# A change to a kernel

A Trainium2 kernel in raw Bass. Each change is traced through the code before it is run; then its result is given, and at the end why.

## The inputs

From the reference program:

~~~python
D_MODEL = 1024
BATCH = 1
SEQ = 512
DEPTH = 2
DEC_BATCH = 1
DEC_SEQ = 64
PAST_LEN = 1024
CHUNK = 64
N_A = DEPTH // 2
N_B = DEPTH - N_A
GROUP = 16
N_GROUPS = D_MODEL // GROUP
P_STATE = 64
HEAD_DIM = 64
V_DIM = 2 * HEAD_DIM
N_HEADS = D_MODEL // V_DIM
D_FF = ((8 * D_MODEL // 3 + 127) // 128) * 128
ROPE_THETA = 10000.0
Q_BLOCK = 128
ALPHA = (2 * DEPTH) ** 0.25
BETA = (8 * DEPTH) ** -0.25
LN_EPS = 1e-5
RMS_EPS = 1e-5
kernel_name = 'yoco_s5_diffattn_streaming_step'
~~~

The reference program's inputs, by name, type and shape:

~~~text
x_prompt: float32 [1, 512, 1024]
x_sample: float32 [1, 64, 1024]
cache_k: float32 [1, 1024, 8, 2, 64]
cache_v: float32 [1, 1024, 8, 128]
state_ssm_re: float32 [1, 1, 64, 64]
state_ssm_im: float32 [1, 1, 64, 64]
ln_g: float32 [2, 3, 1024]
ln_b: float32 [2, 3, 1024]
ffn_w_in: float32 [2, 2, 1024, 5632]
ffn_w_out: float32 [2, 2, 2816, 1024]
ssm_a_re: float32 [1, 64, 64]
ssm_a_im: float32 [1, 64, 64]
ssm_log_dt: float32 [1, 64]
ssm_b_re: float32 [1, 64, 64, 16]
ssm_b_im: float32 [1, 64, 64, 16]
ssm_c_re: float32 [1, 64, 16, 64]
ssm_c_im: float32 [1, 64, 16, 64]
ssm_d: float32 [1, 1024]
ssm_w_glu: float32 [1, 1024, 2048]
attn_w_q: float32 [1, 1024, 1024]
attn_w_kv: float32 [1024, 2048]
attn_lam: float32 [1, 4, 64]
attn_subln_g: float32 [1, 128]
attn_w_o: float32 [1, 1024, 1024]
~~~

## The kernel

This version passes the check below. Parts that the changes do not touch are left out, as marked.

~~~python
import math
from contextlib import ExitStack
import numpy as np
import concourse.bass as bass
from concourse import mybir
F32 = mybir.dt.float32
F32R = mybir.dt.float32r
I32 = mybir.dt.int32
ALU = mybir.AluOpType
ACT = mybir.ActivationFunctionType
AX = mybir.AxisListType
P = 128
D = 1024
DT = D // P
SEQ, DEC, PAST = 512, 64, 1024
T = SEQ + DEC
DEPTH = 2
FF = ((8 * D // 3 + 127) // 128) * 128
FT = FF // P
CHUNK = 64
HD, NH = 64, 8
GROUPS, GC, PS = 64, 16, 64
NPAIR = GROUPS // 2
ALPHA = (2 * DEPTH) ** 0.25
LN_EPS = RMS_EPS = 1e-5
SCALE = HD ** -0.5
TT = [(i * P, min(P, T - i * P)) for i in range(5)]
CS = (slice(0, 2 * P), slice(2 * P, T))
NT = (2 * P, T - 2 * P)
NMAX = max(NT)
TILES_OF = ((0, 1), (2, 3, 4))
BLK = 4
GB = 16
NGRP = (NT[0] // (BLK * GB), NT[1] // (BLK * GB))
NBLK = (NT[0] // BLK, NT[1] // BLK)
LEVELS = 4
PARTS = (8, 7, 7)
KMAX = 8
RAWS, WS, PSS = 4, 3, 4
FIRST, ROWS = {}, []
def _stage(key, count, k):
    FIRST[key] = len(ROWS)
    ROWS.extend([k] * count)
def _ffn(f, h, parts=(0, 1, 2), held=False):
    for p in parts:
        _stage(("in", f, h, p), 2 * PARTS[p], DT)
        if not (held and p == parts[-1]):
            _stage(("out", f, h, p), DT, PARTS[p])
_ffn(0, 0)
_ffn(0, 1, held=True)
_stage(("glu", 0), 2 * DT, DT)
# ... lines 52 to 61 stand in the diff
for _h in range(2):
    _stage(("o", _h), DT, DT)
for _h in range(2):
    _ffn(3, _h)
N_TILES = len(ROWS)
HID = {}
for _f in range(4):
    for _h in range(2):
        for _p in range(len(PARTS)):
            HID[_f, _h, _p] = (2 * _f + _h) * FT + sum(PARTS[:_p])
X_IN, X_GELU, X_LN1, X_LN2, X_LN3, X_ATT, X_LN4 = (8 * i for i in range(7))
X_OF_FFN = (X_IN, X_LN1, X_LN2, X_LN4)
LN_TURN = {(0, 0): 0, (1, 0): 1, (0, 1): 2, (2, 0): 3, (1, 1): 4, (2, 1): 5}
for _l in range(3, 6):
    for _h in range(2):
        LN_TURN[_l, _h] = 2 * _l + _h
LN_OF_FFN = (0, 2, 3, 5)
TWO_PI_1 = 6.28125
TWO_PI_2 = float(np.float32(2 * math.pi - TWO_PI_1))
TWO_PI_3 = float(2 * math.pi - TWO_PI_1 - TWO_PI_2)
LN2_1 = 0.693359375
LN2_2 = math.log(2) - LN2_1
ROUND = 1.5 * 2.0 ** 23
LAM_INIT = 0.8 - 0.6 * math.exp(-0.3 * 1)
def wait(eng, sem, value):
    if value > 0:
        eng.wait_ge(sem, value)
def chained(*works):
    for work in works:
        yield from work
def together(*works):
    going = list(works)
    while going:
        going = [work for work in going if next(work, work) is not work]
        if going:
            yield
def paced(work, steps):
    for _ in range(steps):
        next(work, None)
        yield
    assert next(work, work) is work, "more steps than its place has"
def packed(work, room):
    used = 0
    for size in work:
        used += size
        if used >= room:
            used -= room
            yield
def idle(steps):
    for _ in range(steps):
        yield
def step(beside):
    if beside is not None:
        next(beside, None)
def finish(beside):
    if beside is not None:
        for _ in beside:
            pass
def build(nc, x_prompt, x_sample, cache_k, cache_v, state_re, state_im, ln_g, ln_b, w_in, w_out,
          a_re, a_im, log_dt, b_re, b_im, c_re, c_im, ssm_d, w_glu, w_q, w_kv, attn_lam, subln_g,
          w_o, rope_cos, rope_sin,
          y_prompt, y_sample, p_re, p_im, p_k, p_v, s_re, s_im, s_k, s_v):
    ctx = ExitStack()
    with ctx:
        def sem(name):
            return ctx.enter_context(nc.semaphore(name))
        start = (nc.sbuf_base + 31) // 32 * 32
        room = nc.sbuf_usable_end - start - 64
        ctx.enter_context(nc.sbuf_tensor("slab", [P, room], mybir.dt.uint8))
        class Map:
            def __init__(self, at):
                self.at = at
            def __call__(self, name, shape, dt=F32):
                size = 4 * int(np.prod(shape[1:]))
                t = nc.alloc_sbuf_tensor_at(name, shape, dt, offset=self.at)
                self.at += (size + 31) // 32 * 32
                assert self.at <= start + room, (name, self.at - start, room)
                return t
        keep = Map(start)
        r = keep("r", [P, DT, T])
# ... lines 142 to 147 left out
        wh = [keep(f"wh{s}", [P, KMAX, P], F32R) for s in range(WS)]
        wl = [keep(f"wl{s}", [P, KMAX, P], F32R) for s in range(WS)]
# ... lines 150 to 173 left out
        xtok = [gm("xtok0", [P, D]), gm("xtok1", [P, D])]
# ... lines 175 to 196 left out
        xtok += [gm(f"xtok{i}", [P, D]) for i in TILES_OF[1]]
# ... lines 198 to 214 left out
        kT = km("kT", [P, NH, T])
        vt_at = km.at
        vtok = km("vtok", [P, 5, D])
# ... lines 218 to 221 left out
        ktok = [vm(f"ktok{s}", [P, D]) for s in range(2)]
# ... lines 223 to 231 left out
        otok = Map(h_at)("otok", [P, 5, D])
# ... lines 233 to 241 left out
        sqs = Map(kt_at)("sqs", [DEC, D])
        xa = Map(vt_at)
        pTS = [xa(f"pTS{s}", [P, (PAST // P + 1) * P]) for s in range(2)]
        assert xa.at <= vt_at + 4 * 4 * D
# ... lines 246 to 248 left out
        sqb = [otx(f"sqb{s}", [P, D]) for s in range(2)]
        assert otx.at <= ln_end
        ym = Map(free_at)
        ytok = [ym(f"ytok{i}", [P, D]) for i in range(5)]
        ps = ctx.enter_context(nc.psum_tensor("tile_ps", [P, PSS, 512], F32))
# ... lines 254 to 262 left out
        drained = [sem(f"drained{s}") for s in range(PSS)]
# ... lines 264 to 288 left out
        s_out = sem("stored")
# ... lines 290 to 292 left out
        kv_v = w_kv.rearrange("(k p) c -> p k c", p=P)
# ... lines 294 to 303 left out
        def sp_in(sp, f, h, p):
            n, f0 = FIRST["in", f, h, p], sum(PARTS[:p])
# ... lines 306 to 308 left out
        def sp_out(sp, f, h, p):
            n, f0 = FIRST["out", f, h, p], sum(PARTS[:p])
            for d in range(DT):
                sp_tile(sp, n + d, w_out_v[f // 2, f % 2][:, f0:f0 + PARTS[p]], d * P)
        def sp_ffn(sp, f, h, held=False):
# ... lines 314 to 317 left out
        def sp_plain(sp, key, view, count, after=None):
            for i in range(count):
                sp_tile(sp, FIRST[key] + i, view, i * P)
                if after is not None and i == 6:
                    after(sp)
        def sp_glu(sp, h):
            for i in range(DT):
                n = FIRST["glu", h] + 2 * i
                sp_tile(sp, n, glu_v, i * P + D)
                sp_tile(sp, n + 1, glu_v, i * P)
        def act_hi(act, n):
            if n < N_TILES:
                k = ROWS[n]
                act.wait_ge(w_loaded[n % RAWS], 16 * (n // RAWS) + 16)
                wait(act, tile_done, n - WS + 1)
                nc.scalar.copy(wh[n % WS][:, 0:k, :], raw[n % RAWS][:, 0:k, :]).then_inc(w_hi, 1)
        def dve_lo(dve, n):
            if n < N_TILES:
                k = ROWS[n]
                dve.wait_ge(w_hi, n + 1)
                nc.vector.tensor_tensor(wl[n % WS][:, 0:k, :], raw[n % RAWS][:, 0:k, :],
                                        wh[n % WS][:, 0:k, :].bitcast(F32), ALU.subtract).then_inc(w_lo, 1)
        def act_drained(act, n):
            if n:
                act.wait_ge(drained[(n - 1) % PSS], (n - 1) // PSS + 1)
        def pe_tile(pe, n, h, hi, lo, ready=None, have=0):
            pe.wait_ge(w_lo, n + 1)
            wait(pe, drained[n % PSS], n // PSS)
            o, w = ps[:, n % PSS, 0:NT[h]], n % WS
# ... lines 347 to 354 left out
        def bank(n, h):
            return ps[:, n % PSS, 0:NT[h]]
        def pe_plain(pe, key, h, count, have, beside=None):
            for i in range(count):
                pe_tile(pe, FIRST[key] + i, h, xh[h], xl[h], None if i else x_ready[h], have)
                step(beside)
        def pe_in(pe, f, h, p, beside=None):
            for i in range(2 * PARTS[p]):
                pe_tile(pe, FIRST["in", f, h, p] + i, h, xh[h], xl[h], None if i or p else x_ready[h], X_OF_FFN[f])
                step(beside)
        def pe_out(pe, f, h, p, beside=None):
            for d in range(DT):
                pe_tile(pe, FIRST["out", f, h, p] + d, h, hh, hl, None if d else hl_ready, HID[f, h, p])
                step(beside)
        def act_in(act, f, h, p, beside=None):
            N = NT[h]
            for i in range(PARTS[p]):
                n = FIRST["in", f, h, p] + 2 * i
                act.wait_ge(tile_done, n + 1)
                act_drained(act, n)
                nc.scalar.activation(sil[:, 0:N], bank(n, h), ACT.Silu).then_inc(drained[n % PSS], 1)
                act_hi(act, n + WS)
                step(beside)
                act_hi(act, n + 1 + WS)
                act.wait_ge(drained[(n + 1) % PSS], (n + 1) // PSS + 1)
                nc.scalar.copy(hh[:, i, 0:N], hf[:, 0:N]).then_inc(hh_ready, 1)
                step(beside)
        def act_out(act, f, h, p, beside=None):
            act_prepare(act, ("out", f, h, p), DT, beside)
        def act_prepare(act, key, count, beside):
            for i in range(count):
                act_hi(act, FIRST[key] + i + WS)
                step(beside)
        def dve_in(dve, f, h, p, beside=None):
            N = NT[h]
            for i in range(PARTS[p]):
                n = FIRST["in", f, h, p] + 2 * i
                dve_lo(dve, n + WS)
                step(beside)
                dve.wait_ge(tile_done, n + 2)
                dve.wait_ge(drained[n % PSS], n // PSS + 1)
                wait(dve, hl_ready, HID[f, h, p] + i)
                nc.vector.scalar_tensor_tensor(out=hf[:, 0:N], in0=sil[:, 0:N], scalar=0.5, in1=bank(n + 1, h),
                                               op0=ALU.mult, op1=ALU.mult).then_inc(drained[(n + 1) % PSS], 1)
                dve_lo(dve, n + 1 + WS)
                step(beside)
        def dve_out(dve, f, h, p, beside=None):
            dve_add(dve, ("out", f, h, p), h, 1.0 if p else ALPHA, beside)
        def dve_add(dve, key, h, alpha, beside=None):
            for d in range(DT):
                n = FIRST[key] + d
                dve.wait_ge(tile_done, n + 1)
                nc.vector.scalar_tensor_tensor(out=r[:, d, CS[h]], in0=r[:, d, CS[h]], scalar=alpha, in1=bank(n, h),
                                               op0=ALU.mult, op1=ALU.add).then_inc(drained[n % PSS], 1)
                dve_lo(dve, n + WS)
# ... lines 410 to 420 left out
        def pool_in(pool, f, h, p, beside=None):
# ... lines 422 to 430 left out
        def pool_out(pool, f, h, p, beside=None):
            for d in range(DT):
                if p == len(PARTS) - 1:
                    n = FIRST["out", f, h, p] + d
                    pool_sum(pool, LN_OF_FFN[f], h, d, drained[n % PSS], n // PSS + 1)
# ... lines 436 to 457 left out
        def act_ln(act, ln, h, split=None):
# ... lines 459 to 469 left out
            nc.scalar.activation(cb[:, 0:N], misc[:, 3, 0:N], ACT.Copy, scale=1.0 / D).then_inc(ln_mean, 1)
# ... lines 471 to 477 left out
            nc.scalar.activation(rstd[:, 0:N], misc[:, 3, 0:N], ACT.Sqrt, scale=1.0 / D,
# ... lines 479 to 607 left out
        def dve_setup(dve):
# ... lines 609 to 612 left out
            for d in range(0, DT, 2):
# ... lines 614 to 616 left out
                if d < 2:
                    dve_lo(dve, 0)
            dve_lo(dve, 1)
            dve_lo(dve, 2)
# ... lines 621 to 1139 left out
        def act_states(act):
# ... lines 1141 to 1144 left out
            for k, dst in enumerate((p_re, p_im, s_re, s_im)):
                act.dma_start(dst[0, 0].rearrange("(a b) p -> a (b p)", b=2), strow[:, k, :]).then_inc(s_out, 16)
# ... lines 1147 to 1200 left out
                            mm = nc.tensor.matmul(o.rearrange("p (g i) -> p g i", i=GB), cp2[d][:, ri, q, :],
                                                  hs[:, grp, ri, 4 * d + q, 0:NGRP[h], 0:GB],
                                                  start=False, stop=ri == 1, skip_group_check=True)
                    mm.then_inc(s_ym, 1)
                    yield
            yield from idle(9)
            if h:
                pe.wait_ge(s_fin, 8)
                pe.wait_ge(s_yd, 4 * len(Y_DVE))
                pe.wait_ge(s_ya, 4 * len(Y_ACT))
                for k in range(4):
                    nc.tensor.transpose(misc[0:NPAIR, 0, k * P:(k + 1) * P], hlast[:, k % 2, k // 2, :],
                                        ident[:]).then_inc(s_st, 1)
            yield
        def act_glu(act, h, beside=None):
            for d in range(DT):
                n = FIRST["glu", h] + 2 * d
                act.wait_ge(tile_done, n + 1)
                act_drained(act, n)
                nc.scalar.activation(sil[:, 0:NT[h]], bank(n, h), ACT.Sigmoid).then_inc(drained[n % PSS], 1)
                act_hi(act, n + WS)
                step(beside)
                act_hi(act, n + 1 + WS)
                step(beside)
        def dve_glu(dve, h, beside=None):
            N = NT[h]
            dve.wait_ge(hl_ready, HID[h, 1 - h, 2] + PARTS[2])
            for d in range(DT):
                n = FIRST["glu", h] + 2 * d
                dve_lo(dve, n + WS)
                step(beside)
                dve.wait_ge(tile_done, n + 2)
                dve.wait_ge(drained[n % PSS], n // PSS + 1)
                wait(dve, glu_z, DT * h + d)
                nc.vector.tensor_tensor(hf[:, 0:N], sil[:, 0:N], bank(n + 1, h), ALU.mult
                                        ).then_inc(drained[(n + 1) % PSS], 1)
                dve_lo(dve, n + 1 + WS)
                dve.wait_ge(drained[(n + 1) % PSS], (n + 1) // PSS + 1)
                nc.vector.scalar_tensor_tensor(out=r[:, d, CS[h]], in0=r[:, d, CS[h]], scalar=ALPHA, in1=hf[:, 0:N],
                                               op0=ALU.mult, op1=ALU.add).then_inc(glu_z, 1)
                step(beside)
            dve.wait_ge(glu_z, DT * h + DT)
        def pool_glu(pool, h, beside=None):
            for d in range(DT):
                step(beside)
                pool_sum(pool, 1, h, d, glu_z, DT * h + d + 1)
                step(beside)
        s_swap = sem("halves_swapped")
        s_rot = sem("sine_part")
        s_rope = sem("heads_rotated")
        s_kvt = sem("kv_transposed")
        s_kc = sem("k_rows_copied")
        s_vc = sem("v_rows_copied")
        s_kout = [sem(f"k_stored{s}") for s in range(2)]
        s_cs = sem("rotations_loaded")
        def act_rope(act, key, h, done, beside=None):
            for j in range(NH):
                n = FIRST[key] + j
                act.wait_ge(tile_done, n + 1)
                wait(act, s_rope, done + j)
                if j == 0:
                    act_drained(act, n)
                for a, b in ((0, 32), (32, 0), (64, 96), (96, 64)):
                    nc.scalar.copy(sil[a:a + 32, 0:NT[h]], ps[b:b + 32, n % PSS, 0:NT[h]]).then_inc(s_swap, 1)
                act_hi(act, n + WS)
                step(beside)
        def dve_rope(dve, key, h, done, dst, beside=None):
            N = NT[h]
            dve.wait_ge(s_cs, 32)
            for j in range(NH):
                n = FIRST[key] + j
                dve.wait_ge(s_swap, 4 * (done + j) + 4)
                nc.vector.tensor_tensor(hf[:, 0:N], bank(n, h), cosT[:, CS[h]], ALU.mult
                                        ).then_inc(drained[n % PSS], 1)
                nc.vector.tensor_tensor(sil[:, 0:N], sil[:, 0:N], sinT[:, CS[h]], ALU.mult).then_inc(s_rot, 1)
                dve.wait_ge(drained[n % PSS], n // PSS + 1)
                dve.wait_ge(s_rot, done + j + 1)
                nc.vector.tensor_tensor(dst[:, j, CS[h]], hf[:, 0:N], sil[:, 0:N], ALU.add).then_inc(s_rope, 1)
                dve_lo(dve, n + WS)
                dve.wait_ge(s_rope, done + j + 1)
# ... lines 1281 to 1294 stand in the diff
                t0, n = TT[i]
                wait(pe, s_kc, i)
                if i == TILES_OF[h][0]:
                    pe.wait_ge(s_rope, NH * (h + 1))
                    if h:
                        pe.wait_ge(ln_sd, LN_TURN[3, 0] + 1)
                for j in range(NH):
                    mm = nc.tensor.transpose(mflat[0:n, j * P:(j + 1) * P], kT[:, j, t0:t0 + n], ident[:])
                mm.then_inc(s_kvt, 1)
# ... lines 1304 to 1310 stand in the diff
                                             ident[:])
                mm.then_inc(s_kvt, 1)
                yield from idle(3)
        def act_kv_rows(act, h):
            for i in TILES_OF[h]:
                t0, n = TT[i]
                yield
                act.wait_ge(s_kvt, 2 * i + 1)
                wait(act, s_kout[i % 2], 16 * (i // 2))
                nc.scalar.copy(ktok[i % 2][0:n, :], mflat[0:n, 0:1024]).then_inc(s_kc, 1)
                yield
                act.wait_ge(s_kc, i + 1)
                kd = (p_k[0, t0:t0 + n] if i < 4 else s_k[0]).rearrange("t h m d -> t (h m d)")
                act.dma_start(kd, ktok[i % 2][0:n, :]).then_inc(s_kout[i % 2], 16)
                yield
                act.wait_ge(s_vc, i + 1)
                vd = (p_v[0, t0:t0 + n] if i < 4 else s_v[0]).rearrange("t h e -> t (h e)")
                act.dma_start(vd, vtok[0:n, i, :]).then_inc(s_out, 16)
                yield
        def dve_kv_rows(dve, h):
            if h:
                nc.vector.memset(vtok[DEC:P, 4, :], 0.0)
            for i in TILES_OF[h]:
                t0, n = TT[i]
                yield from idle(2)
                dve.wait_ge(s_kvt, 2 * i + 2)
                nc.vector.tensor_copy(vtok[0:n, i, :], mflat[0:n, 1024:2048]).then_inc(s_vc, 1)
                yield from idle(2)
        ITEMS = 4 * NH
        psb = ps[:].rearrange("p (b m) n -> p b m n", b=2)
        s_qs = sem("queries_staged")
        s_sc = sem("scores")
        s_max = sem("maxima")
        s_exp = sem("exponentials")
        s_pr = sem("probabilities")
        s_pt = sem("p_transposed")
        s_ptc = sem("p_copied")
        s_o = sem("pv_done")
        s_oe = sem("o_copied")
        s_zq = sem("qs_cleared")
        v_mx = sem("v_stats")
        z_qs = sem("sample_queries_staged")
        z_kt = sem("cached_k_transposed")
        z_ktc = sem("cached_k_copied")
        z_sc = sem("sample_scores")
        z_own = sem("sample_own_scores")
        z_big = sem("sample_cached_maxima")
        z_st = sem("sample_stats")
        z_max = sem("sample_maxima")
        z_exp = sem("sample_exponentials")
        z_sum = sem("sample_sums")
        z_w = sem("sample_weights")
        z_pt = sem("sample_p_transposed")
        z_ptc = sem("sample_p_copied")
        z_o = sem("sample_pv_done")
        z_ov = sem("sample_second_map")
        z_fin = sem("sample_heads")
        s_sq = sem("squared_outputs")
        s_nq = sem("squared_norms")
        s_ck = [sem(f"cached_k_loaded{s}") for s in range(2)]
        s_cv = [sem(f"cached_v_loaded{s}") for s in range(2)]
        s_on = sem("heads_normalised")
        s_ns = sem("norm_roots")
        s_nr = sem("norm_scales")
        s_ot = sem("o_transposed")
        s_oh = sem("second_half_of_o_high")
        s_ol = sem("second_half_of_o_low")
        s_kts = sem("sample_keys_copied")
        v_rc = sem("v_reciprocals")
        ITEM = [(i, h) for pair in ((3, 0), (2, 1)) for h in range(NH) for i in pair]
        SQUARED = (3, 0, 1, 2)
        def item(it):
            i, h = ITEM[it]
            return i, h, it % 2, it
        OUT_AT = (3, 4, 5, 6)
        def cached_bank(h):
            return psb[:, h].rearrange("p c n -> p (c n)") if h < 2 else mflat[:, 0:PAST]
        def bank_pair(it):
            return misc[:, 2 * it:2 * it + 2] if it < 2 else psb[:, it % 2]
        def head(t, h, cols):
# ... lines 1391 to 1399 left out
        def pool_attn(pool):
            G = nc.gpsimd
            pool.wait_ge(tile_done, FIRST["q", 1])
# ... lines 1403 to 1419 left out
            for it in range(ITEMS):
                i, h, b, _ = item(it)
                pool.wait_ge(s_rope, (3 if i >= 2 else 2) * NH + h + 1)
# ... lines 1423 to 1429 left out
            pool.wait_ge(s_rope, 4 * NH)
# ... lines 1431 to 1439 left out
        def pe_scores(pe, it):
# ... lines 1441 to 1446 left out
            if 2 <= it < 4:
                for n in range(FIRST["o", 0] - PSS + 2 * b, FIRST["o", 0] - PSS + 2 * b + 2):
                    pe.wait_ge(drained[n % PSS], n // PSS + 1)
            wait(pe, s_exp, 2 * it - 2)
            kn = (i + 1) * P
            for m in range(2):
                o = bank_pair(it)[:, m]
                nc.tensor.matmul(o[:, 0:kn], qs[b][:, m, :], head(kT, h, slice(0, kn)), start=True, stop=False)
# ... lines 1455 to 1619 left out
            def finish(h, b):
                dve.wait_ge(z_ov, h + 1)
                V.scalar_tensor_tensor(out=otok[0:DEC, 4, h * P:(h + 1) * P], in0=misc[0:DEC, 2 + b, 2 * P:3 * P],
                                       scalar=stz[0:DEC, b, 6:7], in1=ov[b][:, :],
                                       op0=ALU.mult, op1=ALU.add).then_inc(z_fin, 1)
# ... lines 1625 to 1708 left out
        def act_attn(act):
# ... lines 1710 to 1715 left out
            for it in range(ITEMS):
# ... lines 1717 to 1724 left out
                if it == 8:
                    act.wait_ge(s_rope, 4 * NH)
                    A.copy(kTs[:, :, :], kT[:, :, SEQ:T]).then_inc(s_kts, 1)
# ... lines 1728 to 1754 left out
                if h in OUT_AT:
                    pair = OUT_AT.index(h)
                    act.wait_ge(s_ot, pair + 1)
                    for q in range(2):
                        for k in range(2):
                            A.activation(xh[k][:, 2 * pair + q, 0:2 * P], misc[:, q, 2 * P * k:2 * P * (k + 1)], ACT.Copy,
                                         scale=small[:, 3:4]).then_inc(s_oh if k else xh_ready[0], 1)
        def sp_attn(sp):
            sp.wait_ge(tile_done, FIRST["q", 1])
            for h in range(NH + 1):
                if h < NH:
                    wait(sp, z_kt, h - 1)
                    sp.dma_start(ck[h % 2][:], cache_k[0].rearrange("(a p) h m d -> p a h (m d)", p=P)[:, :, h]
                                 ).then_inc(s_ck[h % 2], 16)
                v = h - 1
                if v >= 0:
                    wait(sp, z_o, v - 1)
                    sp.dma_start(cv[v % 2][:], cache_v[0].rearrange("(a p) h e -> p a h e", p=P)[:, :, v]
                                 ).then_inc(s_cv[v % 2], 16)
        s_yt = sem("y_transposed")
        s_yca = sem("y_rows_copied_act")
        s_ycd = sem("y_rows_copied_dve")
        s_yo = sem("y_stored")
        def y_psum(i):
            n = TT[i][1]
            pair = {2: ps[0:n, 0:2], 3: ps[0:n, 2:4]}.get(i, misc[0:n, 2:4])
            return pair.rearrange("p c n -> p (c n)")
        def pe_y_rows(pe, i, d):
            t0, n = TT[i]
            return nc.tensor.transpose(y_psum(i)[:, d * P:(d + 1) * P], r[:, d, t0:t0 + n], ident[:])
        def pe_y_a(pe):
            for i in TILES_OF[0]:
                wait(pe, s_yca, i)
                for d in range(DT):
                    pe.wait_ge(ln_out, 8 * 10 + d + 1)
                    mm = pe_y_rows(pe, i, d)
                mm.then_inc(s_yt, 1)
                yield from idle(4)
        def act_y_a(act):
            for i in TILES_OF[0]:
                yield
                act.wait_ge(s_yt, i + 1)
                nc.scalar.copy(ytok[i][:, :], y_psum(i)).then_inc(s_yca, 1)
                yield
                act.wait_ge(s_yca, i + 1)
                act.dma_start(y_prompt[0, TT[i][0]:TT[i][0] + P], ytok[i][:, :]).then_inc(s_yo, 16)
                yield from idle(2)
        def pe_y_b(pe):
            pe.wait_ge(s_yca, 2)
            for n in range(N_TILES - PSS, N_TILES):
                pe.wait_ge(drained[n % PSS], n // PSS + 1)
            for d in range(DT):
                pe.wait_ge(ln_out, 8 * 11 + d + 1)
                for i in TILES_OF[1]:
                    mm = pe_y_rows(pe, i, d)
                    if d == DT - 1:
                        mm.then_inc(s_yt, 1)
        def act_y_b(act):
            for k, i in enumerate((2, 4)):
                act.wait_ge(s_yt, i + 1)
                n = TT[i][1]
                nc.scalar.copy(ytok[i][0:n, :], y_psum(i)).then_inc(s_yca, 1)
                act.wait_ge(s_yca, 3 + k)
                act.dma_start(y_prompt[0, TT[i][0]:TT[i][0] + n] if i < 4 else y_sample[0],
                              ytok[i][0:n, :]).then_inc(s_yo, 16)
        def dve_y_b(dve):
            dve.wait_ge(s_yt, 4)
            nc.vector.tensor_copy(ytok[3][:, :], y_psum(3)).then_inc(s_ycd, 1)
        def sp_y_b(sp):
            sp.wait_ge(s_ycd, 1)
            sp.dma_start(y_prompt[0, TT[3][0]:TT[3][0] + P], ytok[3][:, :]).then_inc(s_yo, 16)
        SECOND, LN0 = 20, 2 * FT + len(PARTS) * DT
        block = ctx.enter_context(nc.Block())
        @block.sync
        def _(sp):
            for i in TILES_OF[0]:
                rows_of_x(sp, i)
            sp_ffn(sp, 0, 0)
            sp_ffn(sp, 0, 1, held=True)
            sp_glu(sp, 0)
# ... lines 1835 to 1844 stand in the diff
            sp_plain(sp, ("o", 0), o_v, DT, after=sp_attn)
            sp_plain(sp, ("o", 1), o_v, DT)
            sp_ffn(sp, 3, 0)
            sp_ffn(sp, 3, 1)
            sp_y_b(sp)
            tables_stored(sp)
            sp.wait_ge(s_kout[0], 48)
            sp.wait_ge(s_kout[1], 32)
            sp.wait_ge(s_out, 16 * (4 + 5))
            sp.wait_ge(s_yo, 80)
        @block.scalar
        def _(act):
            def ffn(f, h, beside=None, parts=(0, 1, 2), held=False):
                for p in parts:
                    act_in(act, f, h, p, beside)
                    if not (held and p == parts[-1]):
                        act_out(act, f, h, p, beside)
            def trig():
                yield from idle(ANGLES)
                act_trig(act)
                yield
            act_setup(act)
            tables = chained(idle(13), paced(trig(), PARAMS), paced(act_tables(act), TABLES))
            beside = together(act_small(act), tables, chained(idle(SECOND), act_second(act)),
                              chained(idle(LN0), act_ln(act, 0, 0), act_s5(act, 0)))
            ffn(0, 0, beside)
            ffn(0, 1, beside, held=True)
            finish(beside)
            act_glu(act, 0)
            beside = act_ln(act, 1, 0, X_LN1)
            act_out(act, 0, 1, 2, beside)
            finish(beside)
            beside = chained(act_ln(act, 0, 1), act_s5(act, 1))
            ffn(1, 0, beside)
            finish(beside)
            act.dma_start(cosT[:, :], rope_cos).then_inc(s_cs, 16)
            act.dma_start(sinT[:, :], rope_sin).then_inc(s_cs, 16)
            beside = act_ln(act, 2, 0, X_LN2)
# ... lines 1883 to 1899 stand in the diff
            beside = act_ln(act, 3, 1, X_LN3)
            act_rope(act, ("q", 0), 0, 2 * NH, beside)
            finish(beside)
            beside = act_attn_start(act)
            act_rope(act, ("q", 1), 1, 3 * NH, beside)
            finish(beside)
            act_attn(act)
            beside = act_attn_end(act)
            act_prepare(act, ("o", 0), DT, beside)
            finish(beside)
            beside = act_ln(act, 4, 0, X_LN4)
            act_prepare(act, ("o", 1), DT, beside)
            finish(beside)
            beside = act_ln(act, 4, 1, X_LN4)
            ffn(3, 0, beside)
            finish(beside)
            beside = chained(act_ln(act, 5, 0), act_y_a(act))
            ffn(3, 1, beside)
            finish(beside)
            finish(act_ln(act, 5, 1))
            act_y_b(act)
        @block.vector
        def _(dve):
            def ffn(f, h, beside=None, held=False):
                for p in range(len(PARTS)):
                    dve_in(dve, f, h, p, beside)
                    if not (held and p == len(PARTS) - 1):
                        dve_out(dve, f, h, p, beside)
            dve_setup(dve)
            tables = chained(idle(13), paced(dve_params(dve), PARAMS),
                             paced(together(dve_tables(dve), dve_powers(dve)), TABLES))
            beside = together(chained(dve_rest(dve), dve_lam(dve)), tables, chained(idle(SECOND), dve_second(dve)),
                              chained(idle(LN0), dve_ln(dve, 0, 0), dve_s5(dve, 0)))
            ffn(0, 0, beside)
            ffn(0, 1, beside, held=True)
            finish(beside)
            dve_glu(dve, 0)
            beside = dve_ln(dve, 1, 0)
            dve_out(dve, 0, 1, 2, beside)
            finish(beside)
            beside = chained(dve_ln(dve, 0, 1), dve_s5(dve, 1))
            ffn(1, 0, beside)
            finish(beside)
            beside = dve_ln(dve, 2, 0)
# ... lines 1944 to 1951 stand in the diff
            finish(beside)
# ... lines 1953 to 1960 stand in the diff
            dve.wait_ge(s_kout[0], 48)
            dve.wait_ge(s_kout[1], 32)
            beside = dve_ln(dve, 3, 1)
            dve_rope(dve, ("q", 0), 0, 2 * NH, qT, beside)
            finish(beside)
            beside = dve_attn_start(dve)
            dve_rope(dve, ("q", 1), 1, 3 * NH, qT, beside)
            finish(beside)
            dve_attn(dve)
            beside = dve_attn_end(dve)
            dve_add(dve, ("o", 0), 0, ALPHA, beside)
            finish(beside)
            beside = dve_ln(dve, 4, 0)
            dve_add(dve, ("o", 1), 1, ALPHA, beside)
            finish(beside)
            beside = dve_ln(dve, 4, 1)
            ffn(3, 0, beside)
            finish(beside)
            beside = dve_ln(dve, 5, 0)
            ffn(3, 1, beside)
            finish(beside)
            finish(dve_ln(dve, 5, 1))
            dve_y_b(dve)
        @block.gpsimd
        def _(pool):
            def ffn(f, h, beside=None, held=False):
                for p in range(len(PARTS)):
                    pool_in(pool, f, h, p, beside)
                    if not (held and p == len(PARTS) - 1):
                        pool_out(pool, f, h, p, beside)
            def o_sums(h, beside=None):
                for d in range(DT):
                    n = FIRST["o", h] + d
                    pool_sum(pool, 4, h, d, drained[n % PSS], n // PSS + 1)
                    step(beside)
            pool_setup(pool)
            beside = together(chained(idle(13 + PARAMS), pool_tables(pool)), chained(idle(SECOND), pool_second(pool)),
                              chained(idle(LN0), pool_ln(pool, 0, 0), pool_s5(pool, 0)))
            ffn(0, 0, beside)
            ffn(0, 1, beside, held=True)
            finish(beside)
            pool_glu(pool, 0)
            beside = pool_ln(pool, 1, 0, X_LN1)
            pool_out(pool, 0, 1, 2, beside)
            finish(beside)
            beside = chained(pool_ln(pool, 0, 1), pool_s5(pool, 1))
            ffn(1, 0, beside)
            finish(beside)
            beside = pool_ln(pool, 2, 0, X_LN2)
            pool_glu(pool, 1, beside)
            finish(beside)
            finish(pool_ln(pool, 1, 1, X_LN1))
            ffn(1, 1)
            beside = pool_ln(pool, 2, 1, X_LN2)
            ffn(2, 0, beside)
            finish(beside)
            beside = pool_ln(pool, 3, 0, X_LN3)
            ffn(2, 1, beside)
            finish(beside)
            finish(pool_ln(pool, 3, 1, X_LN3))
            pool_attn(pool)
            o_sums(0)
            beside = pool_ln(pool, 4, 0, X_LN4)
            o_sums(1, beside)
            finish(beside)
            beside = pool_ln(pool, 4, 1, X_LN4)
            ffn(3, 0, beside)
            finish(beside)
            beside = pool_ln(pool, 5, 0)
            ffn(3, 1, beside)
            finish(beside)
            finish(pool_ln(pool, 5, 1))
        @block.tensor
        def _(pe):
            def ffn(f, h, beside=None, held=False):
                for p in range(len(PARTS)):
                    pe_in(pe, f, h, p, beside)
                    if not (held and p == len(PARTS) - 1):
                        pe_out(pe, f, h, p, beside)
            pe_setup(pe)
            beside = together(pe_rest(pe), chained(idle(13 + PARAMS), pe_tables(pe)), chained(idle(SECOND), pe_second(pe)),
                              chained(idle(LN0), pe_ln(pe, 0, 0), pe_s5(pe, 0)))
            ffn(0, 0, beside)
            ffn(0, 1, beside, held=True)
            finish(beside)
            pe_plain(pe, ("glu", 0), 0, 2 * DT, X_GELU)
            beside = pe_ln(pe, 1, 0)
            pe_out(pe, 0, 1, 2, beside)
            finish(beside)
            beside = chained(pe_ln(pe, 0, 1), pe_s5(pe, 1))
            ffn(1, 0, beside)
            finish(beside)
            beside = pe_ln(pe, 2, 0)
# ... lines 2054 to 2060 stand in the diff
            finish(beside)
# ... lines 2062 to 2068 stand in the diff
            beside = pe_ln(pe, 3, 1)
            pe_plain(pe, ("q", 0), 0, NH, X_LN3, beside)
            finish(beside)
            beside = pe_attn_start(pe)
            pe_plain(pe, ("q", 1), 1, NH, X_LN3, beside)
            finish(beside)
            pe_attn(pe)
            beside = pe_attn_end(pe)
            pe_plain(pe, ("o", 0), 0, DT, X_ATT, beside)
            finish(beside)
            beside = pe_ln(pe, 4, 0)
            pe_plain(pe, ("o", 1), 1, DT, X_ATT, beside)
            finish(beside)
            beside = pe_ln(pe, 4, 1)
            ffn(3, 0, beside)
            finish(beside)
            beside = chained(pe_ln(pe, 5, 0), pe_y_a(pe))
            ffn(3, 1, beside)
            finish(beside)
            finish(pe_ln(pe, 5, 1))
            pe_y_b(pe)
def rope_tables():
    half = HD // 2
    inv = (10000.0 ** (-np.arange(half) / half)).astype(np.float32)
    pos = np.concatenate([np.arange(SEQ), PAST + np.arange(DEC)]).astype(np.float32)
    ang = (inv[:, None] * pos[None, :]).astype(np.float32)
    c, s = np.cos(ang).astype(np.float32), np.sin(ang).astype(np.float32)
    return {"rope_cos": np.concatenate([c, c, c, c]), "rope_sin": np.concatenate([-s, s, -s, s])}
_INS = ["x_prompt", "x_sample", "cache_k", "cache_v", "state_ssm_re", "state_ssm_im", "ln_g", "ln_b",
        "ffn_w_in", "ffn_w_out", "ssm_a_re", "ssm_a_im", "ssm_log_dt", "ssm_b_re", "ssm_b_im",
        "ssm_c_re", "ssm_c_im", "ssm_d", "ssm_w_glu", "attn_w_q", "attn_w_kv", "attn_lam",
        "attn_subln_g", "attn_w_o"]
_OUTS = [(1, SEQ, D), (1, DEC, D), (1, 1, GROUPS, PS), (1, 1, GROUPS, PS), (1, SEQ, NH, 2, HD),
         (1, SEQ, NH, 2 * HD), (1, 1, GROUPS, PS), (1, 1, GROUPS, PS), (1, DEC, NH, 2, HD),
         (1, DEC, NH, 2 * HD)]
def kernel(**inputs):
    import numpy as _np
    import concourse.bacc as _bacc
    from concourse import mybir as _mybir
    from concourse.bass_utils import run_bass_kernel_spmd as _run
    nc = _bacc.Bacc("TRN2", target_bir_lowering=False, num_devices=1)
    arrays, args = {}, []
    consts = rope_tables()
    for name in _INS + list(consts):
        a = _np.ascontiguousarray(inputs[name] if name in inputs else consts[name])
        arrays[f"in_{name}_dram"] = a
        args.append(nc.dram_tensor(f"in_{name}_dram", a.shape, _mybir.dt.from_np(a.dtype), kind="ExternalInput").ap())
    for i, shape in enumerate(_OUTS):
        args.append(nc.dram_tensor(f"out_{i}_dram", shape, F32, kind="ExternalOutput").ap())
    build(nc, *args)
    r = _run(nc, [arrays], core_ids=[0])
    return tuple(r.results[0][f"out_{i}_dram"] for i in range(len(_OUTS)))
~~~

## The check

Each version is built for the chip and then run in the instruction-level simulator with its race detector on. The run must end, and the outputs must be finite and agree with the reference within bounds. A version can fail by a data race, a semaphore race, a deadlock, NaN or inf, wrong values, a read of memory that it has not written, or a refusal by the build. The simulator fills memory that was never written with NaN and refuses most reads of bytes that still belong to an earlier tile.

## Change 1, to the kernel above

~~~diff
--- before.py
+++ after.py
@@ -52,10 +52,12 @@
 _stage(("out", 0, 1, 2), DT, PARTS[2])
 _ffn(1, 0)
 _stage(("glu", 1), 2 * DT, DT)
-_stage(("kv", 0), 2 * DT, DT)
+_stage(("v", 0), NH, DT)
+_stage(("k", 0), NH, DT)
 _ffn(1, 1)
 _ffn(2, 0)
-_stage(("kv", 1), 2 * DT, DT)
+_stage(("v", 1), NH, DT)
+_stage(("k", 1), NH, DT)
 _ffn(2, 1)
 for _h in range(2):
     _stage(("q", _h), DT, DT)
@@ -1281,14 +1283,14 @@
                 step(beside)
         def act_v(act, h, beside=None):
             for j in range(NH):
-                n = FIRST["kv", h] + NH + j
+                n = FIRST["v", h] + j
                 act.wait_ge(tile_done, n + 1)
                 nc.scalar.copy(vT[:, j, CS[h]], bank(n, h)).then_inc(drained[n % PSS], 1)
                 act_hi(act, n + WS)
                 step(beside)
         def dve_v(dve, h, beside=None):
             for j in range(NH):
-                dve_lo(dve, FIRST["kv", h] + NH + j + WS)
+                dve_lo(dve, FIRST["v", h] + j + WS)
                 step(beside)
         def pe_kv_rows(pe, h):
             for i in TILES_OF[h]:
@@ -1304,7 +1306,7 @@
                 yield
                 wait(pe, s_vc, i)
                 if i == TILES_OF[h][0]:
-                    for n_ in range(FIRST["kv", h] + 2 * NH - PSS, FIRST["kv", h] + 2 * NH):
+                    for n_ in range(FIRST["v", h] + NH - PSS, FIRST["v", h] + NH):
                         pe.wait_ge(drained[n_ % PSS], n_ // PSS + 1)
                 for j in range(NH):
                     mm = nc.tensor.transpose(mflat[0:n, 1024 + j * P:1024 + (j + 1) * P], vT[:, j, t0:t0 + n],
@@ -1835,10 +1837,12 @@
             sp_out(sp, 0, 1, 2)
             sp_ffn(sp, 1, 0)
             sp_glu(sp, 1)
-            sp_plain(sp, ("kv", 0), kv_v, 2 * NH)
+            sp_plain(sp, ("v", 0), kv_v[:, :, D:], NH)
+            sp_plain(sp, ("k", 0), kv_v, NH)
             sp_ffn(sp, 1, 1)
             sp_ffn(sp, 2, 0)
-            sp_plain(sp, ("kv", 1), kv_v, 2 * NH)
+            sp_plain(sp, ("v", 1), kv_v[:, :, D:], NH)
+            sp_plain(sp, ("k", 1), kv_v, NH)
             sp_ffn(sp, 2, 1)
             sp_plain(sp, ("q", 0), q_v, NH)
             sp_plain(sp, ("q", 1), q_v, NH)
@@ -1883,17 +1887,20 @@
             act_glu(act, 1, beside)
             finish(beside)
             beside = act_ln(act, 1, 1, X_LN1)
-            act_rope(act, ("kv", 0), 0, 0, beside)
+            act.wait_ge(s_out, 64)
             act_v(act, 0, beside)
-            finish(beside)
+            act_rope(act, ("k", 0), 0, 0, beside)
+            finish(beside)
+            act.wait_ge(s_rope, NH)
             beside = act_kv_rows(act, 0)
             ffn(1, 1, beside)
             finish(beside)
             beside = act_ln(act, 2, 1, X_LN2)
             ffn(2, 0, beside)
             finish(beside)
-            act_rope(act, ("kv", 1), 1, NH)
             act_v(act, 1)
+            act_rope(act, ("k", 1), 1, NH)
+            act.wait_ge(s_rope, 2 * NH)
             beside = chained(act_ln(act, 3, 0, X_LN3), act_kv_rows(act, 1))
             ffn(2, 1, beside)
             finish(beside)
@@ -1944,8 +1951,8 @@
             dve_glu(dve, 1, beside)
             finish(beside)
             beside = dve_ln(dve, 1, 1)
-            dve_rope(dve, ("kv", 0), 0, 0, kT, beside)
             dve_v(dve, 0, beside)
+            dve_rope(dve, ("k", 0), 0, 0, kT, beside)
             finish(beside)
             beside = dve_kv_rows(dve, 0)
             ffn(1, 1, beside)
@@ -1953,8 +1960,8 @@
             beside = dve_ln(dve, 2, 1)
             ffn(2, 0, beside)
             finish(beside)
-            dve_rope(dve, ("kv", 1), 1, NH, kT)
             dve_v(dve, 1)
+            dve_rope(dve, ("k", 1), 1, NH, kT)
             beside = chained(dve_ln(dve, 3, 0), dve_kv_rows(dve, 1))
             ffn(2, 1, beside)
             finish(beside)
@@ -2054,7 +2061,8 @@
             pe_plain(pe, ("glu", 1), 1, 2 * DT, X_GELU, beside)
             finish(beside)
             beside = pe_ln(pe, 1, 1)
-            pe_plain(pe, ("kv", 0), 0, 2 * NH, X_LN2, beside)
+            pe_plain(pe, ("v", 0), 0, NH, X_LN2, beside)
+            pe_plain(pe, ("k", 0), 0, NH, X_LN2, beside)
             finish(beside)
             beside = pe_kv_rows(pe, 0)
             ffn(1, 1, beside)
@@ -2062,7 +2070,8 @@
             beside = pe_ln(pe, 2, 1)
             ffn(2, 0, beside)
             finish(beside)
-            pe_plain(pe, ("kv", 1), 1, 2 * NH, X_LN2)
+            pe_plain(pe, ("v", 1), 1, NH, X_LN2)
+            pe_plain(pe, ("k", 1), 1, NH, X_LN2)
             beside = chained(pe_ln(pe, 3, 0), pe_kv_rows(pe, 1))
             ffn(2, 1, beside)
             finish(beside)
~~~

### Trace

1. Hunks, in order.
 - Staging: `("kv", h)` with 16 rows becomes `("v", h)` and `("k", h)`, 8 rows each, v first.
 - `act_v`, `dve_v`: index base becomes `FIRST["v", h] + j`.
 - `pe_kv_rows`: the `drained` waits cover the last four v tiles.
 - SP: v weights come from `kv_v[:, :, D:]`, k weights from `kv_v`.
 - ACT: v before k, `wait_ge(s_out, 64)` before the first, `wait_ge(s_rope, NH)` and `2 * NH` after the ropes (`sil`, `vT`).
 - DVE: `dve_v` before `dve_rope`. PE: two `pe_plain` calls of 8 tiles.

2. Tile counts. Each old kv stage had 2·DT = 16 rows of k = 8; now there are 8 + 8, so every later FIRST and N_TILES keep their values. SP, ACT, DVE and PE all walk v then k. For tile i the old v column was (8+i)·128 = 1024 + 128i; the view cut at D = 1024 with offset 128i gives the same columns, ending at 2048. The body of `sp_tile` is left out, but it already takes sliced views from `sp_out`. The weights agree. Whether an omitted line still names `("kv", …)` cannot be seen.

3. Weight slots. Does `dve_v`, which waits on no `tile_done`, overwrite `wl` too early? Let v0 = n. `dve_lo(n+3)` waits `w_hi >= n+4`; `act_hi(n+3)` waits `tile_done >= n+1`, so PE has finished tile n, which used the same slot mod 3. Sequence: glu ends with `dve_lo(n-1+3)`, v gives n+3 to n+10, k gives n+11 to n+18, and `dve_in` starts at n+19. There is no gap or repeat, and `act_hi` makes the same series.

4. PSUM banks. v tile j goes to bank (n+j)%4; PE waits for the drain four tiles back. ACT drains v, DVE drains k after `s_swap >= 4*(done+j)+4`, so ACT's four reads of a k bank precede DVE's read. k0 reuses v4's bank after ACT's increment. Each `drained[s]` receives one increment per use, and PE's wait separates uses by different engines. No bank is touched by two engines unordered.

5. `sil` entering rope. `act_drained` at j = 0 formerly waited for the last glu tile, which DVE drained while reading `sil`. Now n-1 is v7, drained by ACT itself, so that direct guard has vanished. Is DVE's last glu read still ordered? The last glu tile is v0-1, and its bank successor is v3. `pe_tile` for v3 waits its `drained` count, and `act_v` at j = 3 waits `tile_done` for v3. DVE's read → PE → ACT therefore orders the first `sil` copy. For h = 1 the tile before v0 is an out tile of ffn(2,0); `sil` readers were drained before PE ran on, so the chain holds again.

6. `sil` leaving rope. The next `act_in` has `act_drained` on k7, but DVE gives that increment after the `hf` multiplication, ahead of its two uses of `sil`. That alone would race with Silu. The added `act.wait_ge(s_rope, NH)` is met by the 8th add into `dst`, which reads `sil` last; for h = 1 it is 16. The totals at those points are exactly 8 and 16, since DVE increments `s_rope` only in ropes. Covered.

7. `hf`. The first `dve_rope` write follows `dve.wait_ge(glu_z, DT * h + DT)` = 16 for glu h = 1, the last DVE read. For h = 1 of the keys, the ffn(2,0) readers on ACT and Pool are behind `hl_ready`, PE's out tiles, and DVE's `tile_done` waits. Rope's end waits `s_rope` itself before `dve_in` writes `hf`.

8. `vT` is now written eight tiles earlier. Who may still use those bytes? Its declaration is left out. Earlier tenants would be second-half S5 buffers. PE's S5 work precedes its v0 tile, and `act_v` waits `tile_done`. DVE's S5 work precedes `dve_glu`, and a DVE drain (glu tile 11) was awaited by PE for glu tile 15. Pool's precedes `pool_ln(2,0)`, and PE waits `x_ready[0]` at X_LN2 before v0. DMA reads of `strow` are outside those chains; `s_out >= 64` waits for all four stores. The only other `s_out` increments are the v stores, issued later by the same ACT queue, so 64 means the full four; the Trainium skill's DMA page says only full counts show completion.

9. Can `s_out >= 64` hang? ACT issues the stores in `act_states`, whose caller is omitted. Its source is the transposes into misc bank 0 at the end of `pe_s5(1)`. K row transposes overwrite that bank in ffn(1,1), so the stores' data must be taken before then. The ACT code shown between has only the `cosT` and `sinT` loads, glu, LN, v and rope, with `finish(beside)` closing `act_s5(act, 1)` after ffn(1,0). The stores are thus issued before the wait, as far as the shown lines tell.

10. `pe_kv_rows`. The K part still waits `s_rope` 8 or 16. The V part waits drains of v4..v7; v0..v3 were awaited by PE for v4..v7, so all eight `vT` rows are present. Those counts are already passed, which is harmless. Does V's transpose into misc banks 2 and 3 still follow LN(1,1) readers? It begins beside ffn(1,1), whose first tile waits `x_ready[1]` at X_LN1, after that LN. For h = 1, `ln_sd >= LN_TURN[3,0] + 1` remains.

11. Interleaving. LN(1,1) gets 16 steps on ACT, DVE and PE, as previously. In v phase DVE's step j needs only `w_hi` from ACT's `act_hi`, issued before ACT's step j. In k phase ACT's swaps for j precede its step j, and its next swap needs `s_rope` from DVE's rope j, issued before DVE's step j. ACT's wait for `s_rope` 8 comes after `finish(beside)`, so it withholds no LN work from DVE. No cycle. `("k", 0)` repeats the `x_ready[0]` wait, already met, and `xh[0]` is the same input.

12. Rows out. `act_kv_rows`, `dve_kv_rows`, `s_kout` and `s_vc` counts are untouched: five tiles, ending 48 and 32.

13. Weighing. No printed line yields a fault. The riskiest new access is ACT's early `vT` write over memory of S5, closed by `act.wait_ge(s_out, 64)` with the PE and `x_ready` chain; next is `sil` reuse, closed by the `s_rope` waits. Residual risk lies in the unseen placement of `vT`. The forecast is a pass.

Verdict before the run: it passes the check (chance of passing: 82 in 100).

### Result

The version passed the check. It also gave the right result on a Trainium2 chip.

## Why change 1 passed

A near version failed with a data race:

~~~text
RaceCondition: Single-core race (core 0)
WRITE(sil_76) without proper synchronization with prior op READ(sil_76) which is DVE instruction #1139, but this WRITE is only synchronized with DVE instructions through #1137.
Prior Instruction I-8137 : DVE TensorTensor wait:S[sine_part]>=8 out=[dt.float32@kT_140_set+4032:[[4608, 128], [1, 256]]] in=[dt.float32@hf_77_set:[[320, 128], [1, 256]], dt.float32@sil_76_set:[[320, 128], [1, 256]]] op=AluOpType.add  update:S[heads_rotated]++1
[cut]
~~~

From that version to this one:

~~~diff
--- before.py
+++ after.py
@@ -1892,4 +1892,5 @@
             act_rope(act, ("k", 0), 0, 0, beside)
             finish(beside)
+            act.wait_ge(s_rope, NH)
             beside = act_kv_rows(act, 0)
             ffn(1, 1, beside)
@@ -1900,4 +1901,5 @@
             act_v(act, 1)
             act_rope(act, ("k", 1), 1, NH)
+            act.wait_ge(s_rope, 2 * NH)
             beside = chained(act_ln(act, 3, 0, X_LN3), act_kv_rows(act, 1))
             ffn(2, 1, beside)
~~~

The change makes the key rope, the last user of `sil` before an FFN, also the last stage before it. In `dve_rope` the increment of `drained[n % PSS]` comes from the `hf` product, and two more DVE instructions then read `sil`. `act_in` guards its Silu write only with `act_drained`, so at the first tile after k7 it knows of the `hf` product alone. The added `act.wait_ge(s_rope, NH)` and `act.wait_ge(s_rope, 2 * NH)` wait for the add, the last reader.

The near version lacks just these two lines. Its message names the add with `S[sine_part]>=8`, writing `kT` at +4032 = 7 · 576, so j = 7 of the first key rope. DVE is known only through #1137, the `hf` product; the add is #1139. The write is likely the first Silu of `ffn(1, 1)`, since the message is cut before it. The second wait's absence alone: not run.

In the old order eight v tiles followed the rope. DVE issued `dve_lo` for v2 after the k7 add, PE needed `w_lo` for v2, and ACT waited for that tile before leaving `act_v`. Now that `dve_lo` serves the third FFN tile, while the Silu waits only for the first.

The rule, that a semaphore covers its producer and not later instructions, comes from the code and message.

The trace in hindsight. The forecast was right. Step 6 decided it: it saw that the k7 `drained` increment precedes both uses of `sil`, predicted the near version's race, and closed it with the `s_rope` counts 8 and 16. Recounted and correct: weight tiles n+3 to n+18 with `dve_in` at n+19, v3 as bank successor of the last glu tile, `glu_z` 16, `s_out` 64, `s_kout` 48 and 32. Step 8 guessed the earlier tenants of `vT`, whose placement is left out; step 9 rested on the unseen caller of `act_states`, and step 10 on the unseen layout of `mflat`. The pass settles the doubts about a stale `("kv", …)` name and a hang at `s_out`; it does not show whether the `s_out` wait was needed.

To carry over. When stages are reordered, find for each shared scratch buffer its new last reader and next writer, and check that what orders them proves that reader complete, for instance a semaphore raised by that compute reader or by a later compute instruction of its engine, and is not just one raised by an earlier instruction that merely drains the PSUM bank. Check also which ordering the stage that used to stand between them gave through weight preparation and PE.
